# A change to a kernel

A Trainium2 kernel in raw Bass. Each change is traced through the code before it is run; then its result is given, and at the end why.

## The inputs

From the reference program:

~~~python
D_MODEL = 1024
BATCH = 1
SEQ = 256
DEPTH = 2
GRID_W = 64
Q_BLOCK = 128
HEAD_DIM = 64
ROPE_THETA = 10000.0
EPS = 1e-6
NEG_INF = -1e30
A_HEADS = 8
A_KV_HEADS = 2
B_HEADS = 8
B_BRANCHES = ((128, 1), (512, 4), (2048, 16))
NUM_BUCKETS = 32
REL_MAX_DISTANCE = 1024
C_HEADS = 16
C_Q_RANK = 256
C_KV_RANK = 128
C_NOPE_DIM = 64
C_ROPE_DIM = 32
C_V_DIM = 64
D_FF = 4 * D_MODEL
A_Q_W = A_HEADS * HEAD_DIM
A_KV_W = A_KV_HEADS * HEAD_DIM
B_W = B_HEADS * HEAD_DIM
AB_IN_W = A_Q_W + 2 * A_KV_W + 3 * B_W
AB_OUT_IN = A_Q_W + B_W
C_DOWN_W = C_Q_RANK + C_KV_RANK + C_ROPE_DIM
C_QK_DIM = C_NOPE_DIM + C_ROPE_DIM
C_OUT_IN = C_HEADS * C_V_DIM
N_EVEN = (DEPTH + 1) // 2
N_ODD = DEPTH // 2
N_MIXERS = 4
RMS_EPS = 1e-6
D_FF_2 = ((8 * D_MODEL // 3 + 255) // 256) * 256
DA_HEAD_DIM = 64
DA_HEADS = D_MODEL // (2 * DA_HEAD_DIM)
DA_QBLOCK = 128
RT_HEADS = 4
RT_KEY_DIM = D_MODEL // RT_HEADS
RT_VAL_DIM = 2 * RT_KEY_DIM
RT_CHUNK = 128
SG_WIDTH = 3 * D_MODEL
SG_GROUPS = 8
def setup_inputs(seed=0):
    out = dict(first_inputs(seed))
    for name, value in second_inputs(seed + 1).items():
        if name != "x":
            out[name + "_2"] = value
    return out
def setup_inputs(seed=0):
    import zlib
    import numpy as np
    out = dict(_drawn_inputs(seed))
    spreads = {}
    factors = {'norm_mix_g': 4.603,
     'a_q_norm_g': 8.0,
     'a_k_norm_g': 8.0,
     'c_q_norm_g': 8.0,
     'c_kv_norm_g': 4.633,
     'ffn1_norm_2': 3.913,
     'ffn2_norm_2': 5.488,
     'da_q_gain_2': 7.313,
     'da_k_gain_2': 7.709,
     'da_subln_2': 10.739,
     'rt_subln_2': 58.045}
    for name, (base, spread) in spreads.items():
        noise = np.random.default_rng([zlib.crc32(name.encode()), seed]).standard_normal(out[name].shape)
        drawn = base * np.exp(spread * noise) if base else spread * noise
        out[name] = __import__('jax').numpy.asarray(drawn.astype(out[name].dtype))
    for name, factor in factors.items():
        out[name] = (out[name] * factor).astype(out[name].dtype)
    return out
~~~

## The kernel

This version passes the check below. Parts that the changes do not touch are left out, as marked.

~~~python
from contextlib import ExitStack
import math
import numpy as np
import concourse.bass as bass
from concourse import mybir
F32 = mybir.dt.float32
F32R = mybir.dt.float32r
BF16 = mybir.dt.bfloat16
ALU = mybir.AluOpType
ACT = mybir.ActivationFunctionType
AX_X = mybir.AxisListType.X
P = 128
T = 256
TB = T // P
D = 1024
KC = D // P
SLAB = 2048
IN_W = SLAB // KC
OUT_K = SLAB // D
RAW = 6
SPLIT = 3
EPS = 1e-6
WARM = 12
FINAL_Q = 4
HD = 64
A_HEADS, B_HEADS, C_HEADS, DA_HEADS, RT_HEADS = 8, 8, 16, 8, 4
C_NOPE, C_ROPE, C_RANK = 64, 32, 256
C_QK = C_NOPE + C_ROPE
RT_DV = 512
D_FF = 4096
D_FF2 = 2816
NB = 32
BRANCHES = ((128, 1), (512, 4), (2048, 16))
LAM_INIT = 0.8 - 0.6 * math.exp(0.0)
REL = 512
WIN = 384
MLP_G = D_FF // IN_W
SWI_G = D_FF2 // IN_W
STAGES = [
# ... lines 40 to 44 left out
FIRST = {}
# ... lines 46 to 49 left out
SLABS = _n
FED = {}
# ... lines 52 to 56 left out
C_ID, C_ONES, C_BLK, C_ROTA, C_ROTC, C_FLIP = (k * P for k in range(6))
C_HOT = 6 * P
C_CNT = C_HOT + REL
C_TAB = C_CNT + REL
C_DEC = C_TAB + 4 * T + TB * T
C_ALL = C_DEC + RT_HEADS * TB * T
G_AQ, G_AK, G_CQ, G_CKV, G_DQ, G_DK, G_SUB, G_RT = 0, 1, 2, 4, 5, 6, 7, 8
G_ALL = G_RT + RT_HEADS * RT_DV // P
def after(static, i, step):
    return static if i is None else i * step + static
def program(nc, weights, x, gains, columns, consts, rel_bias, lam, scratch, out):
    with ExitStack() as ctx:
        def sb(name, shape, dt=F32):
            return ctx.enter_context(nc.sbuf_tensor(name, shape, dt))
        def sem(name):
            return ctx.enter_context(nc.semaphore(name))
        raw = sb("raw", [P, RAW, SLAB])
        whi = sb("whi", [P, SPLIT, SLAB], F32R)
        wlo = sb("wlo", [P, SPLIT, SLAB], F32R)
        h = sb("h", [P, TB, D])
        xn = sb("xn", [P, TB * D])
        xh = sb("xh", [P, KC, T], F32R)
        xl = sb("xl", [P, KC, T], F32R)
        hid = sb("hid", [P, 3, 2 * T])
# ... lines 81 to 88 left out
        eps = sb("eps", [P, 1])
        ssq = sb("ssq", [P, 3])
        table_sb = sb("table_sb", [P, 1])
        half_sum = sb("half_sum", [P, 1])
        std = sb("std", [P, TB])
        rstd = sb("rstd", [P, TB])
        mx = sb("mx", [P, 4, TB])
# ... lines 96 to 100 left out
        ident, ones, blk, rota, rotc = (mats[:, k * P:(k + 1) * P] for k in range(5))
# ... lines 102 to 105 left out
        up = [ctx.enter_context(nc.psum_tensor(f"up{k}", [P, 512], F32)) for k in range(4)]
        accs = ctx.enter_context(nc.psum_tensor("accs", [P, 4, 512], F32))
# ... lines 108 to 110 left out
        slab_used = sem("slab_used")
# ... lines 112 to 126 left out
        xh_ready = sem("xh_ready")
        xl_ready = sem("xl_ready")
        out_stored = sem("out_stored")
        SEMS = {}
        def S(name):
            if name not in SEMS:
                SEMS[name] = sem(name)
            return SEMS[name]
        def W(part, n, k, lo, hi, width=IN_W):
            return part[:, n % SPLIT, k * width + lo:k * width + hi]
        def split_high(act, m, i=None):
            act.wait_ge(raw_loaded[m % RAW], after(16 * (m // RAW + 1), i, 16))
            if m >= SPLIT:
                act.wait_ge(slab_used, after(m - SPLIT + 1, i, RAW))
            nc.scalar.copy(whi[:, m % SPLIT, :], raw[:, m % RAW, :]).then_inc(hi_ready, 1)
        def split_low(dve, m, i=None):
            dve.wait_ge(hi_ready, after(m + 1, i, RAW))
            nc.vector.tensor_tensor(wlo[:, m % SPLIT, :], raw[:, m % RAW, :],
                                    whi[:, m % SPLIT, :].bitcast(F32),
                                    ALU.subtract).then_inc(lo_ready, 1)
        def three(out_ap, sh, sl, mh, ml, first, last):
            nc.tensor.matmul(out_ap, sh, mh, start=first, stop=False)
            nc.tensor.matmul(out_ap, sh, ml, start=False, stop=False)
            return nc.tensor.matmul(out_ap, sl, mh, start=False, stop=last)
        def project_features(n, bank, blocks=(0, 1), middle=None):
            for j in blocks:
                for k in range(KC):
                    if middle and (j, k) == (0, KC // 2):
                        middle()
                    mm = three(bank[:, j * T:(j + 1) * T],
                               W(whi, n, k, j * P, (j + 1) * P), W(wlo, n, k, j * P, (j + 1) * P),
                               xh[:, k, :], xl[:, k, :], k == 0, k == KC - 1)
            return mm
        def project_tokens(n, bank, lo, hi):
            w = hi - lo
            for t in range(TB):
                for k in range(KC):
                    mm = three(bank[:, t * w:(t + 1) * w],
                               xh[:, k, t * P:(t + 1) * P], xl[:, k, t * P:(t + 1) * P],
                               W(whi, n, k, lo, hi), W(wlo, n, k, lo, hi), k == 0, k == KC - 1)
            return mm
        def project_out(n, fh, fl, first=False, last=False, blocks=range(TB), halves=range(2)):
            for t in blocks:
                for k in range(OUT_K):
                    for half in halves:
                        sl = slice(half * 512, half * 512 + 512)
                        mm = three(accs[:, 2 * t + half, :],
                                   fh(k)[:, t * P:(t + 1) * P], fl(k)[:, t * P:(t + 1) * P],
                                   W(whi, n, k, sl.start, sl.stop, D),
                                   W(wlo, n, k, sl.start, sl.stop, D),
                                   first and k == 0, last and k == OUT_K - 1)
            return mm
# ... lines 179 to 196 left out
        def stay_warm(count):
            for _ in range(count):
                nc.tensor.matmul(up[3][:, :], zero[:, 0:P], zero[:, :], start=True, stop=True)
        def first_slabs(pe, n, q):
            turn_block(pe, q, 1)
            pe.wait_ge(lo_ready, n + 1)
            pe.wait_ge(xl_ready, 4 * q + 3)
            project_features(n, up[0], middle=lambda: pe.wait_ge(xl_ready, 4 * q + 4)
                             ).then_inc(slab_used, 1)
            pe.wait_ge(lo_ready, n + 2)
            project_features(n + 1, up[1]).then_inc(slab_used, 1)
        PIECES = ((0, 0, D), (1, 0, D // 2), (1, D // 2, D))
        def tick(r, p):
            if r in (4, 5):
                return 12 + ((1, 3, 4), (2, 5, 6))[r - 4][p]
            return 3 * r + p + 1
        def tick_block(s, t):
            return 9 + 2 * t + (s - 4) if s in (4, 5) else 2 * s + t + 1
        def turn_block(pe, q, t):
            for b in (2 * t, 2 * t + 1):
                pe.wait_ge(xn_ready, 3 * q + (1 if t == 0 else b))
                for c in range(4):
                    f = t * D + (4 * (b % 2) + c) * P
                    mm = nc.tensor.transpose(up[b][:, c * P:(c + 1) * P], xn[:, f:f + P], ident)
                mm.then_inc(turned, 1)
        def square_piece(act, s, p):
            t, lo, hi = PIECES[p]
            act.wait_ge(h_ready, tick(s, p))
            nc.scalar.activation(xn[:, t * D + lo:t * D + hi], h[:, t, lo:hi], ACT.Square,
                                 accum_out=ssq[:, p:p + 1]).then_inc(sum_ready, 1)
        def root_block(act, s, t):
            act.wait_ge(sum_ready, tick(s, 2 * t))
            if t == 1:
                act.wait_ge(half_ready, s + 1)
            nc.scalar.activation(std[:, t:t + 1], ssq[:, 2 * t:2 * t + 1], ACT.Sqrt,
                                 bias=half_sum[:, :] if t else eps[:, :],
                                 scale=1.0 / D).then_inc(std_ready, 1)
        def take_high(act, q, t):
            for b in (2 * t, 2 * t + 1):
                act.wait_ge(turned, 4 * q + b + 1)
                c = 4 * (b % 2)
                nc.scalar.copy(xh[:, c:c + 4, t * P:(t + 1) * P],
                               up[b][:, :].rearrange("p (c n) -> p c n", c=4)).then_inc(xh_ready, 1)
        def norm_scalar(act, q, s, n):
            nc.scalar.activation(table_sb[:, :], eps[:, :], ACT.Sqrt)
            norms = [s - 1, s] if q == FINAL_Q else [s]
            for v in norms:
                square_piece(act, v, 0)
                root_block(act, v, 0)
            square_piece(act, norms[0], 1)
            take_high(act, q, 0)
            for v in norms:
                if v != norms[0]:
                    square_piece(act, v, 1)
# ... lines 251 to 253 left out
            split_high(act, n + 1)
        def scale_block(dve, s, t, dst, factors, done):
            dve.wait_ge(std_ready, tick_block(s, t))
            nc.vector.reciprocal(rstd[:, t:t + 1], std[:, t:t + 1]).then_inc(rstd_ready, 1)
            dve.wait_ge(rstd_ready, tick_block(s, t))
            for block_, lo, hi in PIECES:
                if block_ == t:
                    nc.vector.scalar_tensor_tensor(dst[:, lo:hi], h[:, t, lo:hi], rstd[:, t:t + 1],
                                                   factors[:, lo:hi], ALU.mult, ALU.mult).then_inc(done, 1)
        def half_bias(dve, s):
            dve.wait_ge(sum_ready, tick(s, 1))
            nc.vector.tensor_scalar(half_sum[:, :], ssq[:, 1:2], 1.0 / D, EPS, ALU.mult, ALU.add
                                    ).then_inc(half_ready, 1)
        def take_low(dve, q, t):
            for b in (2 * t, 2 * t + 1):
                dve.wait_ge(xh_ready, 4 * q + b + 1)
                c = 4 * (b % 2)
                nc.vector.tensor_tensor(xl[:, c:c + 4, t * P:(t + 1) * P],
                                        up[b][:, :].rearrange("p (c n) -> p c n", c=4),
                                        xh[:, c:c + 4, t * P:(t + 1) * P].bitcast(F32),
                                        ALU.subtract).then_inc(xl_ready, 1)
        def norm_vector(dve, q, s, n, u=None, factor=1.0):
            def scales(t):
                if q == FINAL_Q:
                    dve.wait_ge(S("final_gain"), 16)
                    scale_block(dve, s - 1, t, h[:, t, :], final_gain, h_ready)
                    if t == 1:
                        half_bias(dve, s)
                dve.wait_ge(gain_loaded, 16 * (q + 1))
                scale_block(dve, s, t, xn[:, t * D:(t + 1) * D], gain[:, :], xn_ready)
            add_piece(dve, u, 0, n, factor)
            split_low(dve, n)
            scales(0)
            add_piece(dve, u, 1, n, factor)
            take_low(dve, q, 0)
            half_bias(dve, s - (q == FINAL_Q))
            add_piece(dve, u, 2, n, factor)
            scales(1)
            take_low(dve, q, 1)
            split_low(dve, n + 1)
        def add_piece(dve, u, p, n, factor):
            if u is None:
                return
            version = u if u < 4 else u + 1
            t, lo, hi = PIECES[p]
            if p == 0:
                dve.wait_ge(h_ready, tick(version, 2))
            if p < 2:
                dve.wait_ge(acc_ready, 2 * u + p + 1)
            else:
                dve.wait_ge(slab_used, n)
            nc.vector.scalar_tensor_tensor(
                h[:, t, lo:hi], accs[:, 2 * t + lo // 512:2 * t + hi // 512, :].rearrange("p a n -> p (a n)"),
                factor, h[:, t, lo:hi], ALU.mult, ALU.add).then_inc(h_ready, 1)
        def zero_sums():
            for b in range(4):
                nc.tensor.matmul(accs[:, b, :], zero[:, 0:P], zero[:, :], start=True, stop=False)
        def feed(name, kind):
# ... lines 312 to 341 left out
            def hidden(g):
                return (lambda k: hidh[:, g % per, k, :]), (lambda k: hidl[:, g % per, k, :])
# ... lines 344 to 359 left out
        def ahead(n, name, kind, left):
            count = 2 * MLP_G if kind == "mlp" else 3 * SWI_G
            return n + 2 < SLABS and n < FIRST[name] + count - left
# ... lines 363 to 400 left out
        PROBS = 4
        def sbank(s):
            return (up[0][:, :], up[1][:, :], accs[:, 3, :])[s % 3]
# ... lines 404 to 406 left out
            def scores(u):
                for m in range(nm_s):
                    s = u * nm_s + m
                    if s >= 3:
                        if a["bias"]:
                            pe.wait_ge(S(nm + "_biased"), s - 2)
                        else:
                            pe.wait_ge(S(nm + "_exp"), TB * (s - 2))
                    for b in range(TB):
                        q, k = a["qk"](u, m)
                        mm = nc.tensor.matmul(sbank(s)[:, b * T:(b + 1) * T],
                                              q[:, b * P:(b + 1) * P], k, start=True, stop=True)
                    mm.then_inc(S(nm + "_scores"), 1)
# ... lines 420 to 447 left out
        def sub_sum(pe, a, c):
            pe.wait_ge(S(a["name"] + "_sq"), c + 1)
            if c >= 1:
                pe.wait_ge(S(a["name"] + "_sub_std"), c)
            nc.tensor.matmul(accs[:, 2, :], ones, hid[:, 2, :],
                             start=True, stop=True).then_inc(S(a["name"] + "_sub_sum"), 1)
# ... lines 454 to 468 left out
            def turned_copy(u):
                act.wait_ge(S(nm + "_turned"), u + 1)
                if u >= 2:
                    act.wait_ge(S(nm + "_o"), u - 1)
                nc.scalar.copy(hid[:, u % 2, :], up[2 + u % 2][:, :]).then_inc(S(nm + "_turned_copy"), 1)
# ... lines 474 to 527 left out
                    nc.vector.tensor_scalar(nmx[:, s % 4, :], mx[:, s % 4, :], -a["scale"], None,
                                            ALU.mult).then_inc(S(nm + "_neg_max"), 1)
# ... lines 530 to 569 left out
        def head_out(u):
            return accs[64 * (u % 2):64 * (u % 2) + 64, (u // 2) % 2, 0:T]
        def area(chunk, n):
            return big[:, chunk * T:(chunk + n) * T].rearrange("p (c n) -> p c n", n=T)
# ... lines 574 to 578 left out
        def half(u):
            return slice(64 * (u % 2), 64 * (u % 2) + 64)
        def bias_b(u, dst, src, done):
            for b in range(TB):
                ins = nc.vector.tensor_tensor(dst[:, b * T:(b + 1) * T], src[:, b * T:(b + 1) * T],
                                              toep[:, u, (1 - b) * P:(1 - b) * P + T], ALU.add)
            ins.then_inc(done, 1)
        def bias_da(u, dst, src, done):
            slope = 2.0 ** (-8.0 * (u + 1) / DA_HEADS)
            nc.vector.scalar_tensor_tensor(dst, dist, slope * 8.0, src[:, :], ALU.mult,
                                           ALU.add).then_inc(done, 1)
# ... lines 590 to 609 left out
        sq2, rs2, qn2, t2 = (xn[:, k * 512:(k + 1) * 512] for k in range(4))
        n_ab = FIRST["ab_in"]
        AB_PLAIN = [1, 3, 5, 6, 7, 8]
        def width(j):
            return 2 * T if j < 2 else T
        def ab_tensor(pe):
            first_slabs(pe, n_ab, 0)
            for s in range(1, 9):
                n = n_ab + s
                pe.wait_ge(lo_ready, n + 1)
                if s >= 4:
                    if s % 2 == 0:
                        pe.wait_ge(S("ab_normed"), (s - 4) // 2 + 1)
                    else:
                        pe.wait_ge(S("ab_plain"), AB_PLAIN.index(s - 4) + 1)
                    if s == 8:
                        pe.wait_ge(S("ab_v"), 1)
                bank = up[s % 4]
                if s == 4:
                    project_features(n, bank, (0,))
                    for t in range(TB):
                        for k in range(KC):
                            mm = three(bank[:, T + t * P:T + (t + 1) * P],
                                       xh[:, k, t * P:(t + 1) * P], xl[:, k, t * P:(t + 1) * P],
                                       W(whi, n, k, P, 2 * P), W(wlo, n, k, P, 2 * P),
                                       k == 0, k == KC - 1)
                elif s >= 7:
                    mm = project_tokens(n, bank, 0, IN_W)
                elif s >= 2:
                    mm = project_features(n, bank)
                if s >= 2:
                    mm.then_inc(slab_used, 1)
                j, w = (s - 1) // 2, width((s - 1) // 2)
                if s in (1, 3, 5):
                    pe.wait_ge(S("ab_sq"), j + 1)
                    nc.tensor.matmul(accs[:, 0, 0:w], blk, sq2[:, 0:w], start=True,
                                     stop=True).then_inc(S("ab_sum"), 1)
                if s in (2, 4, 6):
                    pe.wait_ge(S("ab_normed"), j + 1)
                    nc.tensor.matmul(accs[:, 1, 0:w], rota, qn2[:, 0:w], start=True,
                                     stop=True).then_inc(S("ab_rot"), 1)
        def ab_scalar(act):
            for s in range(9):
                n = n_ab + s
                split_high(act, n + 2)
                if s in (0, 2, 4):
                    w = width(s // 2)
                    act.wait_ge(slab_used, n + 1)
                    nc.scalar.activation(sq2[:, 0:w], up[s % 4][:, 0:w], ACT.Square).then_inc(S("ab_sq"), 1)
                if s in (1, 3, 5):
                    j, w = s // 2, width(s // 2)
                    act.wait_ge(S("ab_sum"), j + 1)
                    if j:
                        act.wait_ge(S("ab_normed"), j)
                    nc.scalar.activation(rs2[:, 0:w], accs[:, 0, 0:w], ACT.Sqrt,
                                         bias=eps[:, :], scale=1.0 / HD).then_inc(S("ab_std"), 1)
        def ab_vector(dve):
            for s in range(9):
                n = n_ab + s
                split_low(dve, n + 2)
                if s in (1, 3, 5):
                    j, w = s // 2, width(s // 2)
                    dve.wait_ge(S("ab_std"), j + 1)
                    nc.vector.reciprocal(rs2[:, 0:w], rs2[:, 0:w]).then_inc(S("ab_rstd"), 1)
                    dve.wait_ge(S("ab_rstd"), j + 1)
                    g = cols[:, G_AQ:G_AQ + 1] if j < 2 else cols[:, G_AK:G_AK + 1]
                    nc.vector.scalar_tensor_tensor(qn2[:, 0:w], up[(s - 1) % 4][:, 0:w], g, rs2[:, 0:w],
                                                   ALU.mult, ALU.mult).then_inc(S("ab_normed"), 1)
                    if j == 2:
                        nc.vector.tensor_copy(va[:, :, :].rearrange("p t n -> p (t n)"), up[0][:, T:2 * T]
                                              ).then_inc(S("ab_v"), 1)
                if s in (2, 4, 6):
                    j, w = s // 2 - 1, width(s // 2 - 1)
                    dve.wait_ge(S("ab_normed"), j + 1)
                    dst = (qa[:, 2 * j:2 * j + 2, :] if j < 2 else ka[:, :, :])
                    for c in range(w // T):
                        nc.vector.tensor_tensor(dst[:, c, :], qn2[:, c * T:(c + 1) * T], cosA,
                                                ALU.mult).then_inc(S("ab_cos"), 1)
                    dve.wait_ge(S("ab_rot"), j + 1)
                    for c in range(w // T):
                        nc.vector.tensor_tensor(t2[:, c * T:(c + 1) * T], accs[:, 1, c * T:(c + 1) * T],
                                                sinA, ALU.mult).then_inc(S("ab_sin"), 1)
                    dve.wait_ge(S("ab_cos"), min(2 * j + 2, 5))
                    dve.wait_ge(S("ab_sin"), min(2 * j + 2, 5))
                    flat = dst.rearrange("p c n -> p (c n)")
                    nc.vector.tensor_tensor(flat, flat, t2[:, 0:w], ALU.add).then_inc(S("ab_roped"), 1)
                if s in AB_PLAIN:
                    dve.wait_ge(slab_used, n + 1)
                    if s < 7:
                        at = 2 * (s == 3 or s == 6)
                        dst = (qb if s < 5 else kb_)[:, at:at + 2, :]
                    else:
                        dst = vb[:, :, (s - 7) * IN_W:(s - 6) * IN_W]
                    nc.vector.tensor_copy(dst, up[s % 4][:, :].rearrange("p (c n) -> p c n", c=2)
                                          ).then_inc(S("ab_plain"), 1)
        def table_tensor(pe):
            pe.wait_ge(S("rel_loaded"), 48)
            nc.tensor.matmul(up[0][0:B_HEADS, :], rel_sb[:, :], hot_sb[:, :], start=True,
                             stop=True).then_inc(S("rel_table"), 1)
# ... lines 709 to 716 left out
        def table_vector(dve):
            dve.wait_ge(S("rel_table"), 1)
            nc.vector.scalar_tensor_tensor(tab_sb[:, :], up[0][0:B_HEADS, :], 8.0, cnt_sb[:, :],
                                           ALU.mult, ALU.add).then_inc(S("rel_sum"), 1)
        def toeplitz_vector(dve):
            for r in range(2):
                for c in range(4):
                    dve.wait_ge(S("rel_flipped"), 4 * r + c + 1)
                    nc.vector.tensor_copy(toep[:, 4 * r + c, :], up[c][:, 0:WIN]).then_inc(S("rel_taken"), 1)
        rel_sb = sb("rel_sb", [NB, B_HEADS])
        hot_sb = sub_rstd[0:NB, :]
        cnt_sb = sub_o[0:B_HEADS, :]
        tab_sb = big[0:B_HEADS, 30 * T:30 * T + REL]
# ... lines 730 to 874 left out
        BANKS6 = [up[k][:, :] for k in range(4)] + [accs[:, k, :] for k in (2, 3)]
        DA_JOB = {0: 0, 1: 1, 3: 2, 4: 3}
        def da_tensor(pe):
            def turn_of_six(i):
                for j in range(6):
                    n = n_d + j
                    if i is not None or j >= 2:
                        pe.wait_ge(lo_ready, after(n + 1, i, RAW))
                        pe.wait_ge(S("da_free"), after(j + 1, i, 6))
                        (project_tokens(n, BANKS6[j], 0, IN_W) if j % 3 == 2
                         else project_features(n, BANKS6[j])).then_inc(slab_used, 1)
                    if j - 1 in DA_JOB:
                        b = DA_JOB[j - 1]
                        pe.wait_ge(S("da_sq"), after(b + 1, i, 4))
                        nc.tensor.matmul(accs[:, b % 2, :], blk, xn[:, (b % 2) * 512:(b % 2 + 1) * 512],
                                         start=True, stop=True).then_inc(S("da_sum"), 1)
            first_slabs(pe, n_d, 5)
            turn_of_six(None)
            with pe.Fori(1, 2) as i:
                turn_of_six(i)
        def da_scalar(act):
            with act.Fori(0, 2) as i:
                for j in range(6):
                    n = n_d + j
                    split_high(act, n + 2, i)
                    if j in DA_JOB:
                        b = DA_JOB[j]
                        act.wait_ge(slab_used, after(n + 1, i, RAW))
                        nc.scalar.activation(xn[:, (b % 2) * 512:(b % 2 + 1) * 512], BANKS6[j], ACT.Square
                                             ).then_inc(S("da_sq"), 1)
                    if j - 1 in DA_JOB:
                        b = DA_JOB[j - 1]
                        act.wait_ge(S("da_sum"), after(b + 1, i, 4))
                        act.wait_ge(S("da_free"), after((5, 6, 7, 8)[b], i, 6))
                        nc.scalar.activation(xn[:, 1024 + (b % 2) * 512:1536 + (b % 2) * 512],
                                             accs[:, b % 2, :], ACT.Sqrt, bias=eps[:, :],
                                             scale=1.0 / HD).then_inc(S("da_std"), 1)
        def da_vector(dve):
            dve.sem_inc(S("da_free"), 6)
            with dve.Fori(0, 2) as i:
                for j in range(6):
                    n = n_d + j
                    split_low(dve, n + 2, i)
                    if j - 1 in DA_JOB:
                        b = DA_JOB[j - 1]
                        rs = xn[:, 1024 + (b % 2) * 512:1536 + (b % 2) * 512]
                        dve.wait_ge(S("da_std"), after(b + 1, i, 4))
                        nc.vector.reciprocal(rs, rs).then_inc(S("da_rstd"), 1)
                        dve.wait_ge(S("da_rstd"), after(b + 1, i, 4))
                        dst = big[:, bass.ds(i * (4 * T) + (2 * (b // 2) + 8 * (b % 2)) * T, 2 * T)]
                        g = cols[:, G_DQ + b % 2:G_DQ + b % 2 + 1]
                        nc.vector.scalar_tensor_tensor(dst, BANKS6[j - 1], g, rs, ALU.mult, ALU.mult
                                                       ).then_inc(S("da_free"), 1)
                    if j % 3 == 2:
                        dve.wait_ge(slab_used, after(n + 1, i, RAW))
                        for t in range(TB):
                            ins = nc.vector.tensor_copy(
                                big[:, bass.ds(i * (2 * T) + (16 * T + t * 4 * T + (j // 3) * T), T)],
                                BANKS6[j][:, t * T:(t + 1) * T])
                        ins.then_inc(S("da_free"), 1)
        def lambda_scalar(act):
            act.wait_ge(S("lam_sums"), 2)
            nc.scalar.activation(ls[:, 2:4], ls[:, 0:2], ACT.Exp).then_inc(S("lam_exp"), 1)
# ... lines 938 to 992 left out
        n_ro = FIRST["rt_out"]
        sqr = [sub_rstd, sub_o]
        def ret_tensor(pe):
            def scores(u):
                for kb in range(TB):
                    for c in range(2):
                        mm = nc.tensor.matmul(up[u % 2][:, kb * T:(kb + 1) * T],
                                              kr[:, 2 * u + c, kb * P:(kb + 1) * P], qr[:, 2 * u + c, :],
                                              start=c == 0, stop=c == 1)
                mm.then_inc(S("r_scores"), 1)
            def out_(u):
                pe.wait_ge(S("r_low"), u + 1)
                if u == RT_HEADS - 1:
                    last_slabs(pe, n_ro + 2 * u, *(features(4 * (u % 2) + 2 * s) for s in range(2)), 9)
                    return
                for s in range(2):
                    n = n_ro + 2 * u + s
                    pe.wait_ge(lo_ready, n + 1)
                    project_out(n, *features(4 * (u % 2) + 2 * s), first=(u == 0 and s == 0)
                                ).then_inc(slab_used, 1)
            pe.wait_ge(S("rt_free"), 4 + 4 * RT_HEADS)
            pe.wait_ge(S("rt_gated"), 2 + 2 * RT_HEADS)
            scores(0)
            for u in range(RT_HEADS):
# ... lines 1017 to 1024 left out
                                              start=kb == 0, stop=kb == TB - 1)
                mm.then_inc(S("r_values"), 1)
                if u + 1 < RT_HEADS:
                    if u >= 1:
                        pe.wait_ge(S("r_std"), u)
                    scores(u + 1)
                if u >= 1:
                    out_(u - 1)
                pe.wait_ge(S("r_sq"), u + 1)
                for c in range(4):
                    mm = nc.tensor.matmul(up[u % 2][:, 0:T], ones, sqr[c // 2][:, (c % 2) * T:(c % 2 + 1) * T],
                                          start=c == 0, stop=c == 3)
                mm.then_inc(S("r_sum"), 1)
            out_(RT_HEADS - 1)
        def ret_scalar(act):
            for u in range(RT_HEADS):
                act.wait_ge(S("r_values"), u + 1)
                if u >= 1:
                    act.wait_ge(S("r_low"), u)
                for c in range(2):
                    ins = nc.scalar.activation(sqr[c][:, :], up[2 + c][:, :], ACT.Square)
                ins.then_inc(S("r_sq"), 1)
                act.wait_ge(S("r_sum"), u + 1)
                nc.scalar.activation(hid[:, 2, 0:T], up[u % 2][:, 0:T], ACT.Sqrt, bias=eps[:, :],
                                     scale=1.0 / RT_DV).then_inc(S("r_std"), 1)
                act.wait_ge(S("r_gate"), u + 1)
                if u >= 2:
                    act.wait_ge(slab_used, n_ro + 2 * (u - 1))
                for c in range(2):
                    ins = nc.scalar.copy(xh[:, 4 * (u % 2) + 2 * c:4 * (u % 2) + 2 * c + 2, :],
                                         sqr[c][:, :].rearrange("p (c n) -> p c n", c=2))
                ins.then_inc(S("r_high"), 1)
                split_high(act, n_ro + 2 * u + 2)
                if u + 1 < RT_HEADS:
                    split_high(act, n_ro + 2 * u + 3)
        def ret_vector(dve):
            def decayed(u):
                dve.wait_ge(S("r_scores"), u + 1)
                if u >= 2:
                    dve.wait_ge(S("r_values"), u - 1)
                nc.vector.tensor_tensor(hid[:, u % 2, :], up[u % 2][:, :], decay[:, u, :], ALU.mult
                                        ).then_inc(S("r_decayed"), 1)
            dve.wait_ge(S("decay_loaded"), 16)
            decayed(0)
            for u in range(RT_HEADS):
                if u + 1 < RT_HEADS:
                    decayed(u + 1)
                dve.wait_ge(S("r_std"), u + 1)
                nc.vector.reciprocal(hid[:, 2, T:2 * T], hid[:, 2, 0:T]).then_inc(S("r_rstd"), 1)
                dve.wait_ge(S("r_rstd"), u + 1)
                for c in range(4):
                    nc.vector.scalar_tensor_tensor(
                        sqr[c // 2][:, (c % 2) * T:(c % 2 + 1) * T], up[2 + c // 2][:, (c % 2) * T:(c % 2 + 1) * T],
                        cols[:, G_RT + 4 * u + c:G_RT + 4 * u + c + 1], hid[:, 2, T:2 * T], ALU.mult,
                        ALU.mult).then_inc(S("r_normed"), 1)
                dve.wait_ge(S("r_normed"), 4 * (u + 1))
                for c in range(2):
                    ins = nc.vector.tensor_tensor(
                        sqr[c][:, :], sqr[c][:, :],
                        gr[:, 4 * u + 2 * c:4 * u + 2 * c + 2, :].rearrange("p c n -> p (c n)"), ALU.mult)
                ins.then_inc(S("r_gate"), 1)
                dve.wait_ge(S("r_high"), u + 1)
                for c in range(2):
                    xs = slice(4 * (u % 2) + 2 * c, 4 * (u % 2) + 2 * c + 2)
                    ins = nc.vector.tensor_tensor(xl[:, xs, :].rearrange("p c n -> p (c n)"), sqr[c][:, :],
                                                  xh[:, xs, :].rearrange("p c n -> p (c n)").bitcast(F32),
                                                  ALU.subtract)
                ins.then_inc(S("r_low"), 1)
                if u + 1 < RT_HEADS:
                    split_low(dve, n_ro + 2 * u + 2)
                    split_low(dve, n_ro + 2 * u + 3)
        def features(c):
            return (lambda k: xh[:, c + k, :]), (lambda k: xl[:, c + k, :])
        def out_tensor(pe, name, done, count, q):
            for d, c in zip(done, count):
                pe.wait_ge(S(d), c)
            for s in range(2):
                n = FIRST[name] + s
                pe.wait_ge(lo_ready, n + 1)
                project_out(n, *features(2 * s), first=s == 0).then_inc(slab_used, 1)
            last_slabs(pe, FIRST[name] + 2, features(4), features(6), q)
        def out_scalar(act, name):
            for s in range(3):
                split_high(act, FIRST[name] + s + 2)
        def out_vector(dve, name):
            for s in range(2):
                split_low(dve, FIRST[name] + s + 2)
# ... lines 1112 to 1301 left out
    def angles(pos, dim):
        inv = f32(10000.0) ** (-np.arange(0, dim, 2, dtype=f32) / f32(dim))
        return pos.astype(f32)[:, None] * inv[None, :]
# ... lines 1305 to 1319 left out
def in_slabs(w):
    n = w.shape[1] // IN_W
    return w.reshape(KC, P, n, IN_W).transpose(2, 1, 0, 3).reshape(n, P, SLAB)
def out_slabs(w):
    n = w.shape[0] // (OUT_K * P)
    return w.reshape(n, OUT_K, P, D).transpose(0, 2, 1, 3).reshape(n, P, SLAB)
# ... lines 1326 to 1344 left out
    def mlp(k):
        return feed_order([in_slabs(i["mlp_w1"][k])], out_slabs(i["mlp_w2"][k]))
    def swi(win, wout):
        return feed_order([in_slabs(win[:, :D_FF2]), in_slabs(win[:, D_FF2:])], out_slabs(wout))
# ... lines 1349 to 1375 left out
    def twice(v):
        return np.concatenate([v, v])
# ... lines 1378 to 1383 left out
def kernel(**inputs):
# ... lines 1385 to 1390 left out
    args = [nc.dram_tensor(k, v.shape, F32, kind="ExternalInput").ap() for k, v in arrays.items()]
    scratch = nc.dram_tensor("rel_scratch", (B_HEADS, REL), F32, kind="Internal").ap()
    out = nc.dram_tensor("out", (1, T, D), F32, kind="ExternalOutput").ap()
# ... lines 1394 to 1396 left out
~~~

## The check

Each version is built for the chip and then run in the instruction-level simulator with its race detector on. The run must end, and the outputs must be finite and agree with the reference within bounds. A version can fail by a data race, a semaphore race, a deadlock, NaN or inf, wrong values, a read of memory that it has not written, or a refusal by the build. The simulator fills memory that was never written with NaN and refuses most reads of bytes that still belong to an earlier tile. The race detector takes semaphore waits and drains, with what follows from them, as order. Queue order serves between TensorE's matmuls and transposes, except in the row-tile case below; on another engine it does not order a compute instruction's write after an earlier compute instruction's read, whatever the distance. It also counts as data races, when nothing orders them, two engines on one PSUM bank and 32-partition quadrant, reads included; two matmuls from different row tiles of one tiling mode into one bank and quadrant; and two Pool instructions in which different Q7 cores both read or both write the same 16 partitions, the cores being counted from each operand's start partition. A wait on an engine's compute instruction covers its earlier compute instructions. Most reads of SBUF or PSUM bytes last written under another tensor's name are refused, padding included.

## Change 1, to the kernel above

~~~diff
--- before.py
+++ after.py
@@ -89,6 +89,8 @@
         eps = sb("eps", [P, 1])
         ssq = sb("ssq", [P, 3])
         table_sb = sb("table_sb", [P, 1])
+        std8 = sb("std8", [P, 2, 8])
+        rstd8 = sb("rstd8", [P, 2, 8])
         half_sum = sb("half_sum", [P, 1])
         std = sb("std", [P, TB])
         rstd = sb("rstd", [P, TB])
@@ -148,18 +150,16 @@
             nc.tensor.matmul(out_ap, sh, mh, start=first, stop=False)
             nc.tensor.matmul(out_ap, sh, ml, start=False, stop=False)
             return nc.tensor.matmul(out_ap, sl, mh, start=False, stop=last)
-        def project_features(n, bank, blocks=(0, 1), middle=None):
+        def project_features(n, bank, blocks=(0, 1)):
             for j in blocks:
                 for k in range(KC):
-                    if middle and (j, k) == (0, KC // 2):
-                        middle()
                     mm = three(bank[:, j * T:(j + 1) * T],
                                W(whi, n, k, j * P, (j + 1) * P), W(wlo, n, k, j * P, (j + 1) * P),
                                xh[:, k, :], xl[:, k, :], k == 0, k == KC - 1)
             return mm
-        def project_tokens(n, bank, lo, hi):
+        def project_tokens(n, bank, lo=0, hi=IN_W, blocks=range(TB)):
             w = hi - lo
-            for t in range(TB):
+            for t in blocks:
                 for k in range(KC):
                     mm = three(bank[:, t * w:(t + 1) * w],
                                xh[:, k, t * P:(t + 1) * P], xl[:, k, t * P:(t + 1) * P],
@@ -200,9 +200,17 @@
         def first_slabs(pe, n, q):
             turn_block(pe, q, 1)
             pe.wait_ge(lo_ready, n + 1)
-            pe.wait_ge(xl_ready, 4 * q + 3)
-            project_features(n, up[0], middle=lambda: pe.wait_ge(xl_ready, 4 * q + 4)
-                             ).then_inc(slab_used, 1)
+            for half in range(2):
+                pe.wait_ge(xh_ready, 4 * q + 3 + half)
+                for k in range(4 * half, 4 * half + 4):
+                    nc.tensor.matmul(up[0][:, 0:T], W(whi, n, k, 0, P), xh[:, k, :], start=k == 0, stop=False)
+                    nc.tensor.matmul(up[0][:, 0:T], W(wlo, n, k, 0, P), xh[:, k, :], start=False, stop=False)
+            for half in range(2):
+                pe.wait_ge(xl_ready, 4 * q + 3 + half)
+                for k in range(4 * half, 4 * half + 4):
+                    nc.tensor.matmul(up[0][:, 0:T], W(whi, n, k, 0, P), xl[:, k, :], start=False,
+                                     stop=k == KC - 1)
+            project_features(n, up[0], (1,)).then_inc(slab_used, 1)
             pe.wait_ge(lo_ready, n + 2)
             project_features(n + 1, up[1]).then_inc(slab_used, 1)
         PIECES = ((0, 0, D), (1, 0, D // 2), (1, D // 2, D))
@@ -243,8 +251,8 @@
             for v in norms:
                 square_piece(act, v, 0)
                 root_block(act, v, 0)
+            take_high(act, q, 0)
             square_piece(act, norms[0], 1)
-            take_high(act, q, 0)
             for v in norms:
                 if v != norms[0]:
                     square_piece(act, v, 1)
@@ -281,13 +289,13 @@
                         half_bias(dve, s)
                 dve.wait_ge(gain_loaded, 16 * (q + 1))
                 scale_block(dve, s, t, xn[:, t * D:(t + 1) * D], gain[:, :], xn_ready)
+            split_low(dve, n)
             add_piece(dve, u, 0, n, factor)
-            split_low(dve, n)
             scales(0)
             add_piece(dve, u, 1, n, factor)
             take_low(dve, q, 0)
+            add_piece(dve, u, 2, n, factor)
             half_bias(dve, s - (q == FINAL_Q))
-            add_piece(dve, u, 2, n, factor)
             scales(1)
             take_low(dve, q, 1)
             split_low(dve, n + 1)
@@ -305,6 +313,15 @@
             nc.vector.scalar_tensor_tensor(
                 h[:, t, lo:hi], accs[:, 2 * t + lo // 512:2 * t + hi // 512, :].rearrange("p a n -> p (a n)"),
                 factor, h[:, t, lo:hi], ALU.mult, ALU.add).then_inc(h_ready, 1)
+        def sum_tokens(dst, squares, heads, first=True, last=True):
+            return nc.tensor.matmul(dst, squares, heads, start=first, stop=last)
+        def spread(dst, column):
+            heads = column.shape[1]
+            w = P // heads
+            for m in range(heads):
+                mm = nc.tensor.matmul(dst[m * w:(m + 1) * w, :], column[:, m:m + 1].broadcast_to([P, w]),
+                                      ident, start=True, stop=True)
+            return mm
         def zero_sums():
             for b in range(4):
                 nc.tensor.matmul(accs[:, b, :], zero[:, 0:P], zero[:, :], start=True, stop=False)
@@ -613,6 +630,13 @@
         def width(j):
             return 2 * T if j < 2 else T
         def ab_tensor(pe):
+            def head_sums(j, w):
+                pe.wait_ge(S("ab_sq"), j + 1)
+                if j:
+                    pe.wait_ge(S("ab_normed"), j)
+                for m in range(w // P):
+                    mm = sum_tokens(accs[:, 0, 2 * m:2 * m + 2], sq2[:, m * P:(m + 1) * P], heads2)
+                mm.then_inc(S("ab_sum"), 1)
             first_slabs(pe, n_ab, 0)
             for s in range(1, 9):
                 n = n_ab + s
@@ -625,7 +649,12 @@
                     if s == 8:
                         pe.wait_ge(S("ab_v"), 1)
                 bank = up[s % 4]
-                if s == 4:
+                j, w = (s - 1) // 2, width((s - 1) // 2)
+                if s in (1, 3, 5) and s > 1:
+                    project_features(n, bank, (0,))
+                    head_sums(j, w)
+                    mm = project_features(n, bank, (1,))
+                elif s == 4:
                     project_features(n, bank, (0,))
                     for t in range(TB):
                         for k in range(KC):
@@ -639,11 +668,13 @@
                     mm = project_features(n, bank)
                 if s >= 2:
                     mm.then_inc(slab_used, 1)
-                j, w = (s - 1) // 2, width((s - 1) // 2)
+                if s == 1:
+                    head_sums(j, w)
                 if s in (1, 3, 5):
-                    pe.wait_ge(S("ab_sq"), j + 1)
-                    nc.tensor.matmul(accs[:, 0, 0:w], blk, sq2[:, 0:w], start=True,
-                                     stop=True).then_inc(S("ab_sum"), 1)
+                    pe.wait_ge(S("ab_rstd"), j + 1)
+                    for m in range(w // P):
+                        mm = spread(accs[:, 0, m * P:(m + 1) * P], rstd8[:, 0, 2 * m:2 * m + 2])
+                    mm.then_inc(S("ab_spread"), 1)
                 if s in (2, 4, 6):
                     pe.wait_ge(S("ab_normed"), j + 1)
                     nc.tensor.matmul(accs[:, 1, 0:w], rota, qn2[:, 0:w], start=True,
@@ -659,9 +690,7 @@
                 if s in (1, 3, 5):
                     j, w = s // 2, width(s // 2)
                     act.wait_ge(S("ab_sum"), j + 1)
-                    if j:
-                        act.wait_ge(S("ab_normed"), j)
-                    nc.scalar.activation(rs2[:, 0:w], accs[:, 0, 0:w], ACT.Sqrt,
+                    nc.scalar.activation(std8[:, 0, 0:w // HD], accs[:, 0, 0:w // HD], ACT.Sqrt,
                                          bias=eps[:, :], scale=1.0 / HD).then_inc(S("ab_std"), 1)
         def ab_vector(dve):
             for s in range(9):
@@ -670,8 +699,10 @@
                 if s in (1, 3, 5):
                     j, w = s // 2, width(s // 2)
                     dve.wait_ge(S("ab_std"), j + 1)
-                    nc.vector.reciprocal(rs2[:, 0:w], rs2[:, 0:w]).then_inc(S("ab_rstd"), 1)
-                    dve.wait_ge(S("ab_rstd"), j + 1)
+                    nc.vector.reciprocal(rstd8[:, 0, 0:w // HD], std8[:, 0, 0:w // HD]).then_inc(S("ab_rstd"), 1)
+                    dve.wait_ge(S("ab_spread"), j + 1)
+                    nc.vector.tensor_copy(rs2[:, 0:w], accs[:, 0, 0:w]).then_inc(S("ab_root"), 1)
+                    dve.wait_ge(S("ab_root"), j + 1)
                     g = cols[:, G_AQ:G_AQ + 1] if j < 2 else cols[:, G_AK:G_AK + 1]
                     nc.vector.scalar_tensor_tensor(qn2[:, 0:w], up[(s - 1) % 4][:, 0:w], g, rs2[:, 0:w],
                                                    ALU.mult, ALU.mult).then_inc(S("ab_normed"), 1)
@@ -723,6 +754,7 @@
                 for c in range(4):
                     dve.wait_ge(S("rel_flipped"), 4 * r + c + 1)
                     nc.vector.tensor_copy(toep[:, 4 * r + c, :], up[c][:, 0:WIN]).then_inc(S("rel_taken"), 1)
+        heads2 = blk[:, 0:P:HD]
         rel_sb = sb("rel_sb", [NB, B_HEADS])
         hot_sb = sub_rstd[0:NB, :]
         cnt_sb = sub_o[0:B_HEADS, :]
@@ -878,16 +910,27 @@
             def turn_of_six(i):
                 for j in range(6):
                     n = n_d + j
-                    if i is not None or j >= 2:
+                    project = project_tokens if j % 3 == 2 else project_features
+                    apart = i is not None or j >= 2
+                    if apart:
                         pe.wait_ge(lo_ready, after(n + 1, i, RAW))
                         pe.wait_ge(S("da_free"), after(j + 1, i, 6))
-                        (project_tokens(n, BANKS6[j], 0, IN_W) if j % 3 == 2
-                         else project_features(n, BANKS6[j])).then_inc(slab_used, 1)
+                        project(n, BANKS6[j], blocks=(0,))
                     if j - 1 in DA_JOB:
                         b = DA_JOB[j - 1]
                         pe.wait_ge(S("da_sq"), after(b + 1, i, 4))
-                        nc.tensor.matmul(accs[:, b % 2, :], blk, xn[:, (b % 2) * 512:(b % 2 + 1) * 512],
-                                         start=True, stop=True).then_inc(S("da_sum"), 1)
+                        pe.wait_ge(S("da_free"), after(j + 3, i, 6))
+                        for m in range(4):
+                            mm = sum_tokens(accs[:, b % 2, 2 * m:2 * m + 2],
+                                            xn[:, (b % 2) * 512 + m * P:(b % 2) * 512 + (m + 1) * P], heads2)
+                        mm.then_inc(S("da_sum"), 1)
+                    if apart:
+                        project(n, BANKS6[j], blocks=(1,)).then_inc(slab_used, 1)
+                    if j - 1 in DA_JOB:
+                        pe.wait_ge(S("da_rstd"), after(b + 1, i, 4))
+                        for m in range(4):
+                            mm = spread(accs[:, b % 2, m * P:(m + 1) * P], rstd8[:, b % 2, 2 * m:2 * m + 2])
+                        mm.then_inc(S("da_spread"), 1)
             first_slabs(pe, n_d, 5)
             turn_of_six(None)
             with pe.Fori(1, 2) as i:
@@ -897,18 +940,16 @@
                 for j in range(6):
                     n = n_d + j
                     split_high(act, n + 2, i)
+                    if j - 1 in DA_JOB:
+                        b = DA_JOB[j - 1]
+                        act.wait_ge(S("da_sum"), after(b + 1, i, 4))
+                        nc.scalar.activation(std8[:, b % 2, :], accs[:, b % 2, 0:8], ACT.Sqrt,
+                                             bias=eps[:, :], scale=1.0 / HD).then_inc(S("da_std"), 1)
                     if j in DA_JOB:
                         b = DA_JOB[j]
                         act.wait_ge(slab_used, after(n + 1, i, RAW))
                         nc.scalar.activation(xn[:, (b % 2) * 512:(b % 2 + 1) * 512], BANKS6[j], ACT.Square
                                              ).then_inc(S("da_sq"), 1)
-                    if j - 1 in DA_JOB:
-                        b = DA_JOB[j - 1]
-                        act.wait_ge(S("da_sum"), after(b + 1, i, 4))
-                        act.wait_ge(S("da_free"), after((5, 6, 7, 8)[b], i, 6))
-                        nc.scalar.activation(xn[:, 1024 + (b % 2) * 512:1536 + (b % 2) * 512],
-                                             accs[:, b % 2, :], ACT.Sqrt, bias=eps[:, :],
-                                             scale=1.0 / HD).then_inc(S("da_std"), 1)
         def da_vector(dve):
             dve.sem_inc(S("da_free"), 6)
             with dve.Fori(0, 2) as i:
@@ -919,8 +960,10 @@
                         b = DA_JOB[j - 1]
                         rs = xn[:, 1024 + (b % 2) * 512:1536 + (b % 2) * 512]
                         dve.wait_ge(S("da_std"), after(b + 1, i, 4))
-                        nc.vector.reciprocal(rs, rs).then_inc(S("da_rstd"), 1)
-                        dve.wait_ge(S("da_rstd"), after(b + 1, i, 4))
+                        nc.vector.reciprocal(rstd8[:, b % 2, :], std8[:, b % 2, :]).then_inc(S("da_rstd"), 1)
+                        dve.wait_ge(S("da_spread"), after(b + 1, i, 4))
+                        nc.vector.tensor_copy(rs, accs[:, b % 2, :]).then_inc(S("da_root"), 1)
+                        dve.wait_ge(S("da_root"), after(b + 1, i, 4))
                         dst = big[:, bass.ds(i * (4 * T) + (2 * (b // 2) + 8 * (b % 2)) * T, 2 * T)]
                         g = cols[:, G_DQ + b % 2:G_DQ + b % 2 + 1]
                         nc.vector.scalar_tensor_tensor(dst, BANKS6[j - 1], g, rs, ALU.mult, ALU.mult
@@ -1000,6 +1043,11 @@
                                               kr[:, 2 * u + c, kb * P:(kb + 1) * P], qr[:, 2 * u + c, :],
                                               start=c == 0, stop=c == 1)
                 mm.then_inc(S("r_scores"), 1)
+            def spread_root(u):
+                pe.wait_ge(S("r_rstd"), u + 1)
+                for t in range(TB):
+                    mm = spread(up[u % 2][:, T + t * P:T + (t + 1) * P], rstd8[:, u % 2, t:t + 1])
+                mm.then_inc(S("r_spread"), 1)
             def out_(u):
                 pe.wait_ge(S("r_low"), u + 1)
                 if u == RT_HEADS - 1:
@@ -1008,8 +1056,11 @@
                 for s in range(2):
                     n = n_ro + 2 * u + s
                     pe.wait_ge(lo_ready, n + 1)
-                    project_out(n, *features(4 * (u % 2) + 2 * s), first=(u == 0 and s == 0)
-                                ).then_inc(slab_used, 1)
+                    f = features(4 * (u % 2) + 2 * s)
+                    project_out(n, *f, first=(u == 0 and s == 0), blocks=(0,))
+                    if s == 0:
+                        spread_root(u + 1)
+                    project_out(n, *f, first=(u == 0 and s == 0), blocks=(1,)).then_inc(slab_used, 1)
             pe.wait_ge(S("rt_free"), 4 + 4 * RT_HEADS)
             pe.wait_ge(S("rt_gated"), 2 + 2 * RT_HEADS)
             scores(0)
@@ -1025,16 +1076,18 @@
                                               start=kb == 0, stop=kb == TB - 1)
                 mm.then_inc(S("r_values"), 1)
                 if u + 1 < RT_HEADS:
-                    if u >= 1:
-                        pe.wait_ge(S("r_std"), u)
                     scores(u + 1)
+                pe.wait_ge(S("r_sq"), u + 1)
+                for t in range(TB):
+                    for c in range(4):
+                        mm = sum_tokens(up[u % 2][:, t:t + 1],
+                                        sqr[c // 2][:, (c % 2) * T + t * P:(c % 2) * T + (t + 1) * P],
+                                        ones[:, 0:1], c == 0, c == 3)
+                mm.then_inc(S("r_sum"), 1)
                 if u >= 1:
                     out_(u - 1)
-                pe.wait_ge(S("r_sq"), u + 1)
-                for c in range(4):
-                    mm = nc.tensor.matmul(up[u % 2][:, 0:T], ones, sqr[c // 2][:, (c % 2) * T:(c % 2 + 1) * T],
-                                          start=c == 0, stop=c == 3)
-                mm.then_inc(S("r_sum"), 1)
+                else:
+                    spread_root(0)
             out_(RT_HEADS - 1)
         def ret_scalar(act):
             for u in range(RT_HEADS):
@@ -1045,7 +1098,7 @@
                     ins = nc.scalar.activation(sqr[c][:, :], up[2 + c][:, :], ACT.Square)
                 ins.then_inc(S("r_sq"), 1)
                 act.wait_ge(S("r_sum"), u + 1)
-                nc.scalar.activation(hid[:, 2, 0:T], up[u % 2][:, 0:T], ACT.Sqrt, bias=eps[:, :],
+                nc.scalar.activation(std8[:, u % 2, 0:TB], up[u % 2][:, 0:TB], ACT.Sqrt, bias=eps[:, :],
                                      scale=1.0 / RT_DV).then_inc(S("r_std"), 1)
                 act.wait_ge(S("r_gate"), u + 1)
                 if u >= 2:
@@ -1070,8 +1123,10 @@
                 if u + 1 < RT_HEADS:
                     decayed(u + 1)
                 dve.wait_ge(S("r_std"), u + 1)
-                nc.vector.reciprocal(hid[:, 2, T:2 * T], hid[:, 2, 0:T]).then_inc(S("r_rstd"), 1)
-                dve.wait_ge(S("r_rstd"), u + 1)
+                nc.vector.reciprocal(rstd8[:, u % 2, 0:TB], std8[:, u % 2, 0:TB]).then_inc(S("r_rstd"), 1)
+                dve.wait_ge(S("r_spread"), u + 1)
+                nc.vector.tensor_copy(hid[:, 2, T:2 * T], up[u % 2][:, T:2 * T]).then_inc(S("r_root"), 1)
+                dve.wait_ge(S("r_root"), u + 1)
                 for c in range(4):
                     nc.vector.scalar_tensor_tensor(
                         sqr[c // 2][:, (c % 2) * T:(c % 2 + 1) * T], up[2 + c // 2][:, (c % 2) * T:(c % 2 + 1) * T],
~~~

### Trace

1. Hunks in order.
- New SBUF `std8`, `rstd8` [P,2,8], 64 bytes per partition each.
- `project_features` loses `middle`; `project_tokens` gains defaults and `blocks`.
- `first_slabs` accumulates the xh products in `up[0]` before the xl products.
- `norm_scalar` moves `take_high(act, q, 0)` ahead of a square.
- `norm_vector` moves `split_low(dve, n)` before piece 0 and piece 2 before `half_bias`.
- New helpers `sum_tokens` and `spread`.
- ab: head sums and spread on accs bank 0, semaphore `ab_spread`, `ab_root`; `heads2` view of `blk`.
- da: the same on accs banks 0 and 1, new `da_free` wait, Sqrt before Square on ScalarE.
- ret: `spread_root` inside `out_`, the sum moved before `out_(u - 1)`, the `r_std` wait removed, statistics in `std8`/`rstd8`.

2. Are the helpers legal? `sum_tokens` has a 128x128 stationary operand and a moving [P,2] or [P,1]; row i of the output is token i. `spread` with two heads has w = 64 and outputs at partitions 0 and 64, each starting its own quadrants; the product with `ident` gives out[i,j] = column[j]. With one head w = 128. Outputs are fp32 in one bank. `start=True` on neighbouring columns clears bits, not data, as the Trainium skill's PSUM page states, and each earlier group is already complete. These hold.

3. Does `first_slabs` overwrite `up[0]` while VectorE still reads it in `take_low(dve, q, 0)`? The `xl_ready` wait is now later. `turn_block(pe, q, 1)` waits `xn_ready` up to 3q+3, incremented in `scales(1)`, after `take_low(0)` on VectorE; that wait covers the earlier reads. Half 0 reads chunks 0..3 after `xh_ready` 4q+3, half 1 reads chunks 4..7 after 4q+4. The low parts wait 4q+3 and 4q+4. Closed.

4. Does the norm reordering block or race? `take_high(0)` waits `turned`, which follows `xn_ready` 3q+1, which follows piece 0 and `acc_ready`. The xh columns 0:128 it writes were read by block 0 products already finished. For q = 4 the `h_ready` order stays 13, 14, 15, 16, 17, 18, matching `tick`. `split_low(n)` needs the high split of slab n, which in `ret_scalar` and `out_scalar` precedes the norm. The feed's lines are left out.

5. ab, job j = 0 at s = 1: PE sums after `ab_sq` 1, ScalarE takes the root, VectorE gives `ab_rstd` 1, PE spreads, VectorE copies to `rs2`. Job 1 at s = 3 waits `ab_sq` 2 and `ab_normed` 1, so bank 0, `std8`, `rstd8` and `rs2` are free. Here `slab_used` for s = 3 is incremented before `pe.wait_ge(S("ab_rstd"), 2)`, and VectorE's `split_low` of slab n_ab+5 needs only `slab_used` n_ab+3. Job 2 uses w = 256, four columns. No cycle.

6. da: is the new `da_free` threshold right? The counter starts at 6 and jobs 0,1 make 7,8, the copy 9, jobs 2,3 make 10,11, the copy 12. Job 2 at j = 4 waits 7 (job 0 done); job 3 at j = 5 waits 8. In trip 1, j = 1 waits 10 and j = 2 waits 11, the last users of banks 0 and 1. `slab_used` rises before the `da_rstd` wait. ScalarE's Sqrt waits for sums issued before block 1 of the same j, so its later Square wait on `slab_used` can be met. Closed.

7. ret, head u = 0. PE does scores(0), values(0), scores(1), waits `r_sq` 1, sums into `up[0]` columns 0 and 1, then `spread_root(0)` waits `r_rstd` 1. VectorE does decayed(0), decayed(1), waits `r_std` 1, and takes the reciprocal. No slab is needed for this, so head 0 goes through.

8. Do the end of head 0 on ScalarE and the start of head 1 on PE still fit? ScalarE's order is: Square(0), Sqrt(0), copies with `r_high` 1, `split_high(act, n_ro + 2 * u + 2)` for slab n_ro+2, then `split_high(act, n_ro + 2 * u + 3)` for slab n_ro+3, and only then the second trip's Square with `r_sq` 2.
The wait in `split_high` is `act.wait_ge(slab_used, after(m - SPLIT + 1, i, RAW))`. With SPLIT = 3, slab n_ro+2 needs `slab_used` n_ro, already reached. Slab n_ro+3 needs n_ro+1, so slab n_ro itself must be consumed.

9. Who consumes slab n_ro? Only `out_(0)` with s = 0, through `project_out(..., blocks=(1,)).then_inc(slab_used, 1)`. It is called at u = 1 by `if u >= 1: out_(u - 1)`. The changed code puts `pe.wait_ge(S("r_sq"), u + 1)` before that call, so at u = 1 PE waits for `r_sq` 2.
ScalarE cannot issue Square(1), the source of `r_sq` 2, while it waits for `slab_used` n_ro+1. PE cannot issue `out_(0)` while it waits for `r_sq` 2. In the earlier version `out_(u - 1)` stood before the `r_sq` wait, which raised the count first.

10. Can anything break the cycle? VectorE does not increment `slab_used`; after low(0) it waits in `split_low(dve, n_ro + 3)` for `hi_ready` n_ro+4, the same missing high split. The left-out lines of `ret_tensor` belong to values and come before `r_values`; the printed slab n_ro product is in `out_`. `ret_scalar` is printed whole.
There is a second cycle too: inside `out_(0)` at s = 0, `spread_root(1)` waits `r_rstd` 2 before `slab_used` is incremented, and that reciprocal follows VectorE's `split_low` of n_ro+3.

11. Removed `r_std` wait before scores(u+1): its safety would rest on a wait in front of values(u), left out. The point is not reached in a harmful way, since scores(2) follows only the already blocked `r_sq` 2 wait of u = 1.

12. Ranking: steps 3 to 6 leave no fault; the cycle of steps 8 and 9 is met on every schedule at the second retention head. The forecast is a run that stops with PE on `r_sq`, ScalarE on `slab_used` and VectorE on `hi_ready`.

Verdict before the run: it deadlocks (chance of passing: 3 in 100).

### Result

The version deadlocked.

~~~text
DeadlockException: Deadlock detected!
simulate(): machine quiescent with 39 timeline(s) still parked — deadlock:
  core 0 I-10895: parked on SemWait { wait: SyncWait { sync_type: semaphore, id: 96, ant_name: Some("barrier_Pool_Activation_PE_DVE_SP_gather"), wait_mode: sem_ge_imm, wait_value: Some(4), wait_reg: None }, receive_overhead_ns: 8 }
  core 0 I-10898: parked on SemWait { wait: SyncWait { sync_type: semaphore, id: 107, ant_name: Some("lo_ready"), wait_mode: sem_ge_reg, wait_value: None, wait_reg: Some("SP_tmp_66") }, receive_overhead_ns: 0 }
  core 0 I-1525: parked on SemWait { wait: SyncWait { sync_type: semaphore, id: 108, ant_name: Some("slab_used"), wait_mode: sem_ge_imm, wait_value: Some(226), wait_reg: None }, receive_overhead_ns: 8 }
  core 0 I-3337: parked on SemWait { wait: SyncWait { sync_type: semaphore, id: 106, ant_name: Some("hi_ready"), wait_mode: sem_ge_imm, wait_value: Some(229), wait_reg: None }, receive_overhead_ns: 7 }
  core 0 I-9925: parked on SemWait { wait: SyncWait { sync_type: semaphore, id: 189, ant_name: Some("r_sq"), wait_mode: sem_ge_imm, wait_value: Some(2), wait_reg: None }, receive_overhead_ns: 29 }
[cut]
~~~

## Trying a fix

Steps 8 to 10 found this fault, both cycles included: PE on `r_sq` 2, `slab_used` 226 (`n_ro` + 1), `hi_ready` 229 (`n_ro` + 4). The message is cut. Slab `n_ro + 2 * u + 3` must be split one head later on both engines; moving `out_` forward would restore only the first order.

~~~diff
--- before.py
+++ after.py
@@ -1108,7 +1108,7 @@
                                          sqr[c][:, :].rearrange("p (c n) -> p c n", c=2))
                 ins.then_inc(S("r_high"), 1)
+                if u >= 1:
+                    split_high(act, n_ro + 2 * u + 1)
                 split_high(act, n_ro + 2 * u + 2)
-                if u + 1 < RT_HEADS:
-                    split_high(act, n_ro + 2 * u + 3)
         def ret_vector(dve):
             def decayed(u):
@@ -1146,7 +1146,8 @@
                                                   ALU.subtract)
                 ins.then_inc(S("r_low"), 1)
+                if u >= 1:
+                    split_low(dve, n_ro + 2 * u + 1)
                 if u + 1 < RT_HEADS:
                     split_low(dve, n_ro + 2 * u + 2)
-                    split_low(dve, n_ro + 2 * u + 3)
         def features(c):
             return (lambda k: xh[:, c + k, :]), (lambda k: xl[:, c + k, :])
~~~

Each head now splits only slabs whose `slab_used` counts come from `out_(u - 1)`, which needs no later head's squares. The order stays 2; 3, 4; 5, 6; 7, with the high split of 8 last, so counts match. The second slab of `out_(u)` is ready at the end of head u. The remaining risks are left-out waits in values and `last_slabs`, and a race the stop hid. The removed `r_std` wait is likely covered by the wait that frees `up[2]` and `up[3]`. Chance of passing: 85 in 100.

The patched version passed the check.

The run confirms that the cycles are gone; the patched version was not run on a chip. The fault is cured and the sum stays ahead of `out_(u - 1)`. Slabs `n_ro` + 3, 5 and 7 are split a head later, behind the copies.
"must be split one head later" is too strong: `out_(u - 1)` before the `r_sq` wait, with `spread_root(u)` after the sum, breaks both cycles. "`slab_used` counts come from `out_(u - 1)`" fails at head 0, which has none.

## Why change 1 failed

The deciding rule comes from the code: each engine's stream stops at its wait, and here each awaited increment lies behind another engine's wait. Before the change, `out_(u - 1)` stood ahead of the `r_sq` wait and held no wait for `r_rstd`, so it freed the slab first. The Trainium skill's hang page names unsatisfiable semaphore waits as a cause of hangs, so a chip would hang too (not run).

The trace in hindsight. The verdict was right, and steps 8 and 9 decided it. Step 10's second cycle is real in the failing version by its code and absent from the patched one. The printed message shows only the first cycle, since PE parked on `r_sq` 2 before it reached `spread_root(1)`.

Step 11 is false: "scores(2) follows only the already blocked `r_sq` 2 wait of u = 1". At u = 1 `scores(u + 1)` stands before that wait, so PE passes it before parking. The Sqrt(0) read of `up[0]` is ordered by the `r_rstd` 1 wait in `spread_root(0)`. The order after VectorE's copy to `hid` rests on left-out lines, and the passing run reports no race there.

Step 4 leans partly on left-out feed and norm lines. The passing run shows no fault in the parts that steps 3 to 6 treat, in the simulator.

To carry over. When a wait is moved ahead of work that releases a ring slot, check whether the engine raising the awaited semaphore, or one that it waits on, must first refill a slot which that work frees. Do the same for a wait inserted inside the work before its release.
